# A change to a kernel

A Trainium2 kernel in raw Bass. Each change is traced through the code before it is run; then its result is given, and at the end why.

## The inputs

From the reference program:

~~~python
D_MODEL = 1024
BATCH = 1
SEQ = 1024
DEPTH = 2
DEC_BATCH = 8
DEC_SEQ = 8
PAST_LEN = 8192
PAGE_SIZE = 128
N_EVEN = (DEPTH + 1) // 2
N_ODD = DEPTH // 2
HEAD_DIM = 64
SB_HEADS = 8
SB_WIDTH = SB_HEADS * HEAD_DIM
SB_BLOCK = 128
SSM_WIDTH = D_MODEL // 2
SSM_GROUP = 16
SSM_GROUPS = SSM_WIDTH // SSM_GROUP
SSM_STATE = 64
DIL_PATTERNS = ((128, 1), (512, 4), (2048, 16))
DIL_HEADS = 4
DIL_WIDTH = DIL_HEADS * HEAD_DIM
DIL_BLOCK = 128
ML_HEADS = 4
ML_HEAD_DIM = 128
ML_WIDTH = ML_HEADS * ML_HEAD_DIM
ML_CHUNK = 64
D_FF = 4 * D_MODEL
ROPE_THETA = 10000.0
LN_EPS = 1e-5
DN_ALPHA = (2 * DEPTH) ** 0.25
DN_BETA = (8 * DEPTH) ** -0.25
EVEN_IN = 3 * SB_WIDTH + SSM_WIDTH
EVEN_OUT = SB_WIDTH + SSM_WIDTH
ODD_IN = 3 * len(DIL_PATTERNS) * DIL_WIDTH + 4 * ML_WIDTH + 2 * ML_HEADS
ODD_OUT = DIL_WIDTH + ML_WIDTH
kernel_name = "hybrid_sb_s5_dilated_mlstm_step"
~~~

The reference program's inputs, by name, type and shape:

~~~text
x_prompt: float32 [1, 1024, 1024]
x_sample: float32 [8, 8, 1024]
cache_sb_kv: float32 [1, 640, 128, 2, 8, 64]
state_ssm: float32 [1, 8, 2, 32, 64]
cache_dil0_kv: float32 [1, 8, 128, 2, 4, 64]
cache_dil1_kv: float32 [1, 8, 512, 2, 4, 64]
cache_dil2_kv: float32 [1, 8, 2048, 2, 4, 64]
state_mlstm_c: float32 [1, 8, 4, 128, 128]
state_mlstm_n: float32 [1, 8, 4, 128]
state_mlstm_m: float32 [1, 8, 4]
page_table: int32 [8, 64]
w_in_even: float32 [1, 1024, 2048]
w_out_even: float32 [1, 1024, 1024]
sb_bias: float32 [1, 8]
ssm_lambda_re: float32 [1, 32, 64]
ssm_lambda_im: float32 [1, 32, 64]
ssm_log_dt: float32 [1, 32]
ssm_b_re: float32 [1, 32, 64, 16]
ssm_b_im: float32 [1, 32, 64, 16]
ssm_c_re: float32 [1, 32, 16, 64]
ssm_c_im: float32 [1, 32, 16, 64]
ssm_d: float32 [1, 32, 16]
ssm_w_glu: float32 [1, 512, 512]
w_in_odd: float32 [1, 1024, 4360]
w_out_odd: float32 [1, 768, 1024]
mlstm_b_if: float32 [1, 2, 4]
ln_mix_g: float32 [2, 1024]
ln_mix_b: float32 [2, 1024]
ln_ffn_g: float32 [2, 1024]
ln_ffn_b: float32 [2, 1024]
ffn_w1: float32 [2, 1024, 4096]
ffn_w2: float32 [2, 4096, 1024]
~~~

## The kernel

This version passes the check below. Parts that the changes do not touch are left out, as marked.

~~~python
from contextlib import ExitStack
import numpy as np
import concourse.bass as bass
import concourse.mybir as mybir
F32 = mybir.dt.float32
I32 = mybir.dt.int32
F32R = mybir.dt.float32r
ALU = mybir.AluOpType
ACT = mybir.ActivationFunctionType
AX = mybir.AxisListType
P = 128
SEQ = 1024
DB, DS = 8, 8
NSMP = DB * DS
NT = SEQ + NSMP
D = 1024
KD = D // P
TT = 9
NTP = TT * P
N_SLICES = [(0, 512), (512, 512), (1024, NSMP)]
EPS = 1e-5
ALPHA = 4 ** 0.25
# ... lines 23 to 27 left out
def rows_of(t):
    return P if t < TT - 1 else NSMP
# ... lines 30 to 33 left out
        self.nc, self.io, self.ctx = nc, io, ctx
# ... lines 35 to 47 left out
    def sem(self, name):
        self.sems.append(self.nc.alloc_semaphore(name))
        return self.sems[-1]
    def late_sem(self, name, value):
        sem = self.nc.alloc_semaphore(name)
# ... lines 53 to 64 left out
class Ahead:
    def __init__(self, K, name, shape, source, side="right", at=None):
        self.K, self.source, self.ctx = K, source, ExitStack()
# ... lines 68 to 71 left out
        self.ready = K.nc.alloc_semaphore(name + "_ld")
# ... lines 73 to 83 left out
    def __init__(self, eng, sem, base=0):
        self.eng, self.sem, self.n, self.base = eng, sem, 0, base
# ... lines 86 to 93 left out
def turn_and_project(K, T, xH, xL, qT_at, uT_at):
    nc, io = K.nc, K.io
    w_in = io["w_in_even"][0].rearrange("(k p) n -> p k n", p=P)
    RING, PIECES, NB = 4, 4, 6
    PK = KD // PIECES
    with ExitStack() as ctx:
# ... lines 100 to 108 left out
        banks = [ctx.enter_context(nc.psum_tensor(f"pe_b{i}", [P, 512], F32)) for i in range(NB)]
        turn_b = [ctx.enter_context(nc.psum_tensor(f"pe_t{i}", [P, 4, P], F32)) for i in range(2)]
        x_loaded, w_loaded = [K.sem(f"pe_x{i}") for i in range(RING)], [K.sem(f"pe_w{i}") for i in range(4)]
        ident_loaded, turned, x_high, x_low, padded = (K.sem("pe_" + n) for n in ("id", "trn", "xh", "xl", "pad"))
        w_high, w_low, done, v_stored, const_set = (K.sem("pe_" + n) for n in ("wh", "wl", "done", "vst", "const"))
# ... lines 114 to 131 left out
        def high_weights(a, s):
            a.wait_ge(w_loaded[HOME[s]], 16 * NTH[s])
            for n in range(PIECES):
                source, high, _ = w_parts(s, n)
                a.activation(high, source, ACT.Copy).then_inc(w_high, 1)
        def low_weights(v, s):
            for n in range(PIECES):
                source, high, low = w_parts(s, n)
# ... lines 140 to 146 left out
        def low_tile(v, t):
            r = rows_of(t)
            for h in range(2):
                f, cols = slice(4 * h, 4 * h + 4), slice(t * P, t * P + r)
                v.wait_ge(x_high, 2 * t + h + 1)
                v.tensor_tensor(xL[:, f, cols], turn_b[h][:, :, 0:r], xH[:, f, cols].bitcast(F32), ALU.subtract).then_inc(x_low, 1)
        def copy(eng, which, run, split_tile, split_weights):
# ... lines 154 to 157 left out
            for i, u in enumerate(units):
                s, kind, f, n0, nn = u
# ... lines 160 to 178 left out
        with nc.Block() as block:
# ... lines 180 to 240 left out
            def _(pe):
# ... lines 242 to 251 left out
                for i, u in enumerate(units):
                    s, kind, f, n0, nn = u
                    if kind == "v" and s == 0:
                        pe.wait_ge(x_low, 2 * f + 2)
# ... lines 256 to 268 left out
                    else:
                        for k in range(KD):
                            if i == begin[s] and k % PK == 0:
                                pe.wait_ge(w_low, PIECES * s + k // PK + 1)
# ... lines 273 to 278 left out
def stick_prompt(K, T, I, space):
    nc, io = K.nc, K.io
    NB = SEQ // P
# ... lines 282 to 292 left out
        loaded, cleared, logits, left, read, summed, weights, turned, out_done, out_copied, kept = (
            K.sem("sp_" + n) for n in ("ld", "clr", "lg", "left", "read", "sum", "w", "trn", "od", "oc", "kept"))
# ... lines 295 to 453 left out
        self.K = K
# ... lines 455 to 466 left out
        io = self.K.io
# ... lines 468 to 490 left out
    nc, io = K.nc, K.io
# ... lines 492 to 744 left out
        self.K = K
# ... lines 746 to 751 left out
        io, ld = self.K.io, self.loaded
        flat = lambda n: io[n][0].rearrange("g p -> (g p)").rearrange("(j p) -> p j", p=P)
        with self.K.nc.allow_non_contiguous_dma(reason="small"):
# ... lines 755 to 762 left out
class SpaceFactors:
    def __init__(self, K, I, ctx):
        self.K, self.I = K, I
# ... lines 766 to 788 left out
    def vector(self, v):
# ... lines 790 to 803 left out
        v.sem_inc(self.lrdt_set, 1)
# ... lines 805 to 819 left out
        v.sem_inc(self.red_set, 1)
# ... lines 821 to 883 left out
def state_space(K, T, I, F):
    nc, io = K.nc, K.io
    uT = T["uT"]
    K.sems.append(I.loaded)
    with ExitStack() as ctx:
# ... lines 889 to 909 left out
        banks = [ctx.enter_context(nc.psum_tensor(f"s5_b{i}", [P, 512], F32)) for i in range(8)]
# ... lines 911 to 917 left out
        with nc.Block() as block:
# ... lines 919 to 943 left out
            def _(a):
# ... lines 945 to 961 left out
                a.sem_inc(S["h0"], 1)
# ... lines 963 to 978 left out
            def _(v):
# ... lines 980 to 989 left out
                for r, (x, y, op, sem) in enumerate(((0, 1, ALU.subtract, S["wr"]), (1, 0, ALU.add, S["wi"]))):
# ... lines 991 to 994 left out
                    v.sem_inc(sem, 1)
                def output_weights():
# ... lines 997 to 1007 left out
                    v.sem_inc(S["ca"], 1)
# ... lines 1009 to 1033 left out
                def back(q):
# ... lines 1035 to 1046 left out
                    v.sem_inc(S["Hn"], 1)
# ... lines 1048 to 1054 left out
                def sample_finals():
# ... lines 1056 to 1067 left out
                    v.sem_inc(S["fin"], 1)
# ... lines 1069 to 1074 left out
                v.sem_inc(S["lastr"], 1)
# ... lines 1076 to 1078 left out
                v.tensor_copy(outp[:, :, :], banks[7][0:SJ, 0:2 * P].rearrange("p (r s) -> p r s", r=2)).then_inc(S["osem"], 1)
                for q in range(4):
                    v.wait_ge(S["fturn"], 2 + q)
                    v.tensor_copy(outs[:, 4 * q:4 * q + 4, :], banks[3 if q % 2 else 7][0:2 * DB, :].rearrange("p (j s) -> p j s", j=4)).then_inc(S["osem"], 1)
# ... lines 1083 to 1172 left out
def gate_and_project(K, T, ahead):
    nc, io = K.nc, K.io
    GATES = [(0, 1), (1, 2), (3, 3), (6, 2)]
    NG = len(GATES)
    with ExitStack() as ctx:
        sb = lambda name, shape: ctx.enter_context(nc.sbuf_tensor("gp_" + name, shape, F32))
        wg, sq, y = sb("wg", [P, 4, 512]), sb("sq", [P, 4, NT]), sb("y", [P, 4, NT])
        banks = [ctx.enter_context(nc.psum_tensor(f"gp_b{i}", [P, 512], F32)) for i in range(8)]
# ... lines 1181 to 1185 left out
        with nc.Block() as block:
# ... lines 1187 to 1214 left out
            def _(a):
# ... lines 1216 to 1219 left out
                for i, (s, f) in enumerate(units):
# ... lines 1221 to 1223 left out
                    a.activation(sq[:, f, tokens(s)], banks[i % 8][:, 0:GATES[s][1] * NC], ACT.Sigmoid).then_inc(gates, 1)
            @block.tensor
            def _(pe):
                pe.wait_ge(ld, 16)
                for i, (s, f) in enumerate(units):
# ... lines 1229 to 1232 left out
                    for k in range(4):
                        mm = pe.matmul(banks[i % 8][:, 0:GATES[s][1] * NC], wg[:, k, f * P:(f + 1) * P], y[:, k, tokens(s)],
                                       start=(k == 0), stop=(k == 3))
                    mm.then_inc(done, 1)
def project_and_norm(K, tag, weights, kt, residual, gain, bias, high_part, low, ahead, given=None, high_w=None):
    nc, io = K.nc, K.io
    LAG = 2
    with ExitStack() as ctx:
        sb = lambda name, shape: ctx.enter_context(nc.sbuf_tensor(f"{tag}_{name}", shape, F32))
# ... lines 1242 to 1248 stand in the diff
        x_high, x_split, w_high, w_split = (K.sem(f"{tag}_{n}") for n in ("xh", "xs", "wh", "ws"))
        given_loaded = K.sem(f"{tag}_gg")
        x_loaded = [K.sem(f"{tag}_x{t}") for t in range(TT)]
        gb_loaded, done, added, steps, agg_ready, std_ready = (K.sem(f"{tag}_{n}") for n in ("gb", "dn", "ad", "dve", "agg", "std"))
        centred, scaled, normed, turned, high, split = (K.sem(f"{tag}_{n}") for n in ("cen", "scl", "nrm", "trn", "high", "low"))
        with nc.Block() as block:
            @block.sync
            def _(sp):
# ... lines 1257 to 1260 left out
                    for n in range(2):
                        sp.dma_start(given_gb[:, n, :], given[n].partition_broadcast(P)).then_inc(given_loaded, 16)
                sp.dma_start(gb[:, 0, :], gain.partition_broadcast(P)).then_inc(gb_loaded, 16)
                sp.dma_start(gb[:, 1, :], bias.partition_broadcast(P)).then_inc(gb_loaded, 16)
# ... lines 1265 to 1270 stand in the diff
            def _(pe):
                def project(t):
                    r = rows_of(t)
                    for c in range(2):
                        u = 2 * t + c
                        if u >= 4:
                            pe.wait_ge(added, u - 3)
                        ts, cs = slice(t * P, t * P + r), slice(c * 512, (c + 1) * 512)
                        if high_w and c == 0:
                            pe.wait_ge(x_split, t + 1)
                        for k in range(kt):
                            if high_w is None:
                                mm = pe.matmul(out_b[u % 4][0:r, :], K.xT[:, k, ts], w[:, k, cs], start=(k == 0), stop=(k == kt - 1))
                                continue
                            if t == 0:
                                pe.wait_ge(w_split, c * kt + k + 1)
                            parts = (low[:, k, ts], high_w.part(k)[:, cs]), (high_part[:, k, ts], high_w.part(k)[:, cs]), (low[:, k, ts], low_w[:, k, cs])
                            for n, (x, wk) in enumerate(parts):
                                mm = pe.matmul(out_b[u % 4][0:r, :], x, wk, start=(k == 0 and n == 0), stop=(k == kt - 1 and n == 2))
                        mm.then_inc(done, 1)
                def turn(t):
                    r = rows_of(t)
                    pe.wait_ge(normed, t + 1)
                    for h in range(2):
                        u = 2 * t + h
                        if u >= 4:
                            pe.wait_ge(split, u - 3)
                        for c in range(4):
                            f = (4 * h + c) * P
                            mm = pe.transpose(turn_b[u % 4][:, c, 0:r], K.x[0:r, t, f:f + P], K.ident[0:r, 0:r])
# ... lines 1301 to 1311 stand in the diff
                def add(t):
                    r = rows_of(t)
                    v.wait_ge(x_loaded[t], 16)
                    if given:
# ... lines 1316 to 1319 left out
                    for c in range(2):
                        cols = slice(c * 512, (c + 1) * 512)
                        v.wait_ge(done, 2 * t + c + 1)
                        v.scalar_tensor_tensor(K.x[0:r, t, cols], K.x[0:r, t, cols], ALPHA, out_b[(2 * t + c) % 4][0:r, :],
                                               ALU.mult, ALU.add).then_inc(added, 1)
                        v.wait_ge(added, 2 * t + c + 1)
# ... lines 1326 to 1335 left out
                def add_bias(t):
# ... lines 1337 to 1339 left out
                    v.wait_ge(scaled, t + 1)
                    v.tensor_tensor(K.x[0:r, t, :], K.x[0:r, t, :], gb[0:r, 1, :], ALU.add).then_inc(normed, 1)
                def split_low(t):
                    r = rows_of(t)
                    for h in range(2):
                        v.wait_ge(high, 2 * t + h + 1)
                        f, cols = slice(4 * h, 4 * h + 4), slice(t * P, t * P + r)
                        v.tensor_tensor(low[:, f, cols], turn_b[(2 * t + h) % 4][:, :, 0:r], high_part[:, f, cols].bitcast(F32),
                                        ALU.subtract).then_inc(split, 1)
                def low_tile(t):
                    ts = slice(t * P, t * P + rows_of(t))
                    v.wait_ge(x_high, t + 1)
                    v.tensor_tensor(high_part[:, 0:kt, ts], K.xT[:, 0:kt, ts], low[:, 0:kt, ts].bitcast(F32), ALU.subtract).then_inc(x_split, 1)
                def low_weights(c):
                    for k in range(kt):
                        cs = slice(c * 512, (c + 1) * 512)
                        v.wait_ge(w_high, c * kt + k + 1)
                        v.tensor_tensor(low_w[:, k, cs], w[:, k, cs], high_w.part(k)[:, cs].bitcast(F32), ALU.subtract).then_inc(w_split, 1)
# ... lines 1358 to 1375 left out
            def _(g):
                g.wait_ge(gb_loaded, 32)
                for t in range(TT):
                    r = rows_of(t)
                    g.wait_ge(centred, t + 1)
                    g.tensor_tensor(K.x[0:r, t, :], K.x[0:r, t, :], gb[0:r, 0, :], ALU.mult).then_inc(scaled, 1)
            @block.scalar
            def _(a):
                def high_tile(t):
                    ts = slice(t * P, t * P + rows_of(t))
                    a.activation(low[:, 0:kt, ts], K.xT[:, 0:kt, ts], ACT.Copy).then_inc(x_high, 1)
                if high_w:
                    high_tile(0)
                    a.wait_ge(weights.ready, 16)
                    for c in range(2):
                        for k in range(kt):
                            a.activation(high_w.part(k)[:, c * 512:(c + 1) * 512], w[:, k, c * 512:(c + 1) * 512], ACT.Copy).then_inc(w_high, 1)
                    high_tile(1)
                for t in range(TT + LAG):
# ... lines 1395 to 1400 left out
                    if t >= LAG:
                        s = t - LAG
                        r = rows_of(s)
                        for h in range(2):
                            u = 2 * s + h
                            a.wait_ge(turned, u + 1)
                            if h == 0:
                                a.wait_ge(done, 2 * s + 2)
                            a.activation(high_part[:, 4 * h:4 * h + 4, s * P:s * P + r], turn_b[u % 4][:, :, 0:r], ACT.Copy).then_inc(high, 1)
# ... lines 1410 to 1422 stand in the diff
    with ExitStack() as ctx:
        sb = lambda name, shape, dt=F32: ctx.enter_context(nc.sbuf_tensor(f"{tag}_{name}", shape, dt))
        raw, loaded = first_w1.w, first_w1.ready
        turn = ahead is not None
        w1h = [first_w1.high, sb("w1h_1", [P, KD, FC], F32R)]
        w1l1_at = next_left(nc)
        w1l = [first_w1.low, sb("w1l_1", [P, KD, FC], F32R)]
        w2h, w2l = (sb(n, [P, KF, D], F32R) for n in ("w2h", "w2l"))
        last_w2h, last_w2l = (nc.alloc_sbuf_tensor_at(f"{tag}_last_{n}", [P, KF, D], F32R, offset=at)
                              for n, at in (("w2h", first_w1.high_at), ("w2l", first_w1.low_at)))
        h = sb("h", [P, HSLOTS, THIRDS[0][1]])
        stats, agg = sb("stats", [P, TT, 2, 6]), sb("agg", [P, TT, 2])
        std, rstd, shift = (sb(n, [P, TT]) for n in ("std", "rstd", "shift"))
# ... lines 1436 to 1442 stand in the diff
        gb_loaded, steps_done, agg_ready, std_ready, shift_ready, normed, scaled_up, biased, turned, turn_kept, stored, first_stored = (
# ... lines 1444 to 1450 stand in the diff
            else:
                eng.wait_ge(normed, t + 1)
        def turned_to(t, k):
            return K.xT[:, k, t * P:t * P + rows_of(t)]
        w1_high, w2_high, w1_split, w2_split = (K.sem(f"{tag}_{n}") for n in ("w1h", "w2h", "w1s", "w2s"))
        def steps(body, last):
            def run(eng):
                body(0, 0)
                with eng.Fori(0, NFC // 2 - 1) as i:
                    body(i, 1)
                    body(i, 2)
                body(NFC // 2 - 1, 1)
                if last:
                    last(NFC // 2 - 1, 2)
            return run
        count = lambda i, c, per, extra=0: i * (2 * per) + (c * per + extra)
        first = lambda i, c: isinstance(i, int) and i == 0 and c == 0
        final = lambda i, c: isinstance(i, int) and 2 * i + c == NFC - 1
        with nc.Block() as block:
            @block.sync
            def _(sp):
                def load_w1(i, c):
                    sp.dma_start(raw[:, :].rearrange("p (k n) -> p k n", k=KD), w1d[:, :, bass.ds(i * (2 * FC) + c * FC, FC)]).then_inc(loaded, 16)
                def load_w2(i, c):
                    sp.dma_start(raw[:, :].rearrange("p (f n) -> p f n", f=KF),
                                 w2d[bass.ds(i * 2 + c, 1)].rearrange("a p f n -> p (a f) n")).then_inc(loaded, 16)
                def body(i, c):
# ... lines 1478 to 1488 stand in the diff
                    load_w2(i, c - 1)
                if turn:
                    with nc.allow_non_contiguous_dma(reason="small"):
                        for n, src in enumerate((gain, bias)):
                            sp.dma_start(gcol[:, n, :], src.rearrange("(k p) -> p k", p=P), allow_slow_non_contiguous=True).then_inc(gb_loaded, 16)
                steps(body, last)(sp)
                if not turn:
                    sp.wait_ge(up, NFC * UP)
                    for n, src in enumerate((gain, bias)):
                        sp.dma_start(gb[:, n, :], src.partition_broadcast(P)).then_inc(gb_loaded, 16)
                for t in range(TT):
# ... lines 1500 to 1504 left out
                    if turn and t == 6:
                        sp.wait_ge(first_stored, 16 * 4)
                        sp.wait_ge(turned, 2 * 4)
                        ahead.start(sp)
# ... lines 1509 to 1511 left out
            def _(pe):
                def products(out, pairs):
                    parts = [p for (ah, al), (bh, bl) in pairs for p in ((ah, bh), (ah, bl), (al, bh))]
                    for n, (a, b) in enumerate(parts):
                        mm = pe.matmul(out, a, b, start=(n == 0), stop=(n == len(parts) - 1))
                    return mm
                def go_up(i, c):
# ... lines 1519 to 1530 stand in the diff
                    pe.wait_ge(h_split, count(i, c, UP, UP))
                    for u in range(DOWN):
                        ts, cs = slice(u // 2 * P, (u // 2 + 1) * P), slice(u % 2 * 512, (u % 2 + 1) * 512)
                        pe.wait_ge(added, count(i, c, DOWN, u + 1))
                        bank = dn_b[(c * DOWN + u) % 4]
                        if u < DOWN - 2:
                            mm = products(bank[:, :], [((hh[:, s, k, ts], hl[:, s, k, ts]), (w2h[:, k, cs], w2l[:, k, cs])) for k in range(KF)])
                        else:
                            for n, (k, w) in enumerate((k, w) for k in range(KF) for w in (w2h, w2l)):
                                mm = pe.matmul(bank[:, :], hh[:, s, k, ts], w[:, k, cs], start=(n == 0), stop=(n == 2 * KF - 1))
                        mm.then_inc(down, 1)
                def part_of_sum(u, s):
                    high_w, low_w = ((w2h, w2l), (last_w2h, last_w2l))[s]
                    ts, cs = slice(u // 2 * P, (u // 2 + 1) * P), slice(u % 2 * 512, (u % 2 + 1) * 512)
                    bank = dn_b[u % 4]
                    if u >= DOWN - 2 and s == 0:
                        pe.matmul(bank[0:NSMP, :], K.ident[NSMP:P, NSMP:P], K.x[NSMP:P, TT - 1, cs], start=True, stop=False)
                    for k in range(KF):
                        if u < DOWN - 2:
                            out, high, low = bank[:, :], hh[:, s, k, ts], hl[:, s, k, ts]
                        else:
                            out, high, low = bank[0:NSMP, :], hh[:, s, k, SEQ:NT], hh[:, s, k, NT:NTP]
# ... lines 1553 to 1556 left out
                def go_down_twice():
                    FIRST = 4
                    pe.wait_ge(w2_split, NFC - 1)
                    for u in range(FIRST):
                        pe.wait_ge(added, PAIR * DOWN + u + 1)
                        part_of_sum(u, 0)
                    pe.wait_ge(w2_split, NFC)
                    pe.wait_ge(h_split, NFC * UP)
                    for u in range(DOWN):
                        if u >= FIRST:
                            pe.wait_ge(added, PAIR * DOWN + u + 1)
# ... lines 1568 to 1591 left out
            def _(a):
                def high_w1(i, c, nth):
                    a.wait_ge(loaded, nth)
                    a.activation(flat(w1h[c % 2][:, :, :]), raw[:, :], ACT.Copy).then_inc(w1_high, 1)
                def high_w2(i, c, nth):
                    a.wait_ge(loaded, nth)
                    a.wait_ge(down, count(i, c, DOWN))
                    a.activation(flat(w2h[:, :, :]), raw[:, :], ACT.Copy).then_inc(w2_high, 1)
                def high_last_w2():
                    a.wait_ge(loaded, 32 * NFC)
# ... lines 1602 to 1625 stand in the diff
                steps(body, None)(a)
                def keep_turned(t):
                    r = rows_of(t)
                    for q in range(2 if t < LATE else 1):
                        n = 2 * t + q
                        a.wait_ge(turned, n + 1)
                        for f in range(4):
                            k = 4 * q + f
                            ins = a.activation(turned_to(t, k), up_b[n % 4][:, f * P:f * P + r], ACT.Identity,
# ... lines 1635 to 1645 left out
                            a.activation(K.x[0:r, t, :], K.x[0:r, t, :], ACT.Identity, bias=shift[0:r, t:t + 1],
                                         scale=rstd[0:r, t:t + 1]).then_inc(normed_late if turn else normed, 1)
                    if turn and t >= LAG:
                        keep_turned(t - LAG)
            @block.gpsimd
# ... lines 1651 to 1657 stand in the diff
                        if n0 + nn > SEQ:
                            ins = low(hh[:, c % 2, f, NT:NTP], SEQ, NT, n0)
                        ins.then_inc(h_split, 1)
                steps(body, None)(g)
# ... lines 1662 to 1671 left out
            def _(v):
                def low_last_w2():
                    v.wait_ge(w2_high, NFC)
                    v.tensor_tensor(flat(last_w2l[:, :, :]), raw[:, :], flat(last_w2h[:, :, :]).bitcast(F32), ALU.subtract).then_inc(w2_split, 1)
                def low_w(high_done, low, high, done, i, c):
                    v.wait_ge(high_done, count(i, c, 1, 1))
                    v.tensor_tensor(flat(low[:, :, :]), raw[:, :], flat(high[:, :, :]).bitcast(F32), ALU.subtract).then_inc(done, 1)
                def add(i, c, units):
                    for u in units:
                        t, r, cs = u // 2, rows_of(u // 2) if isinstance(i, int) and 2 * i + c == PAIR else P, slice(u % 2 * 512, (u % 2 + 1) * 512)
                        v.wait_ge(down, count(i, c, DOWN, u + 1))
                        if u == 0:
# ... lines 1684 to 1706 stand in the diff
                    low_w(w1_high, w1l[(c + 1) % 2], w1h[(c + 1) % 2], w1_split, i, c + 1)
                    add(i, c - 1, range(DOWN // 2, DOWN))
                def last(i, c):
                    for t in range(TT + 1):
# ... lines 1711 to 1721 left out
                def statistics(t):
                    r = rows_of(t)
                    for q in range(2):
                        v.wait_ge(added, 4 + PAIR * DOWN + 2 * t + q + 1)
# ... lines 1726 to 1761 left out
def dilated_project(K, G, g, weights, ahead):
    nc, io = K.nc, K.io
# ... lines 1764 to 1767 left out
    with ExitStack() as ctx:
# ... lines 1769 to 1779 left out
        ld, qk_done, v_done, products, rotated, v_copied, turned, copied, v_stored, q_kept = (
# ... lines 1781 to 1783 left out
        x_high, x_split, w_high, w_split, v_high, v_split = (K.sem(tag + n) for n in ("xh", "xs", "wh", "ws", "vh", "vs2"))
        given = lambda t: K.xT[:, :, SEQ:NT] if t == TT - 1 else K.xT[:, :, tile_tokens(g, t)]
        out_p, out_s = io[f"dil{g}_prompt"][0, 0].rearrange("t c h d -> t c (h d)"), io[f"dil{g}_sample"][0].rearrange("b s c h d -> (b s) c (h d)")
        def stores(t):
            if t == TT - 1:
                return [(slice(0, NSMP), out_s[:, :, :])]
            first = SEQ - min(window, SEQ)
# ... lines 1791 to 1798 left out
        with nc.Block() as block:
# ... lines 1800 to 1814 left out
            def _(pe):
                def project(t):
                    r = rows_of(t)
                    pe.wait_ge(x_split, t + 1)
                    if t >= 2:
                        pe.wait_ge(products, t - 1)
                    for k in range(KD):
                        if t == 0:
                            pe.wait_ge(w_split, k + 1)
                        high, low = xh[:, t % 2, k, 0:r], xl[:, t % 2, k, 0:r]
# ... lines 1825 to 1831 left out
                    for k in range(KD):
                        high, low = xh[:, t % 2, k, 0:r], xl[:, t % 2, k, 0:r]
# ... lines 1834 to 1850 left out
            def _(v):
                def low_tile(t):
                    r = rows_of(t)
                    v.wait_ge(x_high, t + 1)
                    v.tensor_tensor(xl[:, t % 2, :, 0:r], given(t), xh[:, t % 2, :, 0:r].bitcast(F32), ALU.subtract).then_inc(x_split, 1)
                low_tile(0)
                for k in range(KD):
                    v.wait_ge(w_high, k + 1)
# ... lines 1859 to 1863 left out
                for t in range(TT):
# ... lines 1865 to 1874 left out
                    ins.then_inc(products, 1)
            @block.gpsimd
            def _(p):
                for t in range(TT):
                    r = rows_of(t)
                    p.wait_ge(products, t + 1)
# ... lines 1881 to 1892 left out
            def _(a):
                def high_tile(t):
# ... lines 1895 to 1897 left out
                    a.activation(xh[:, t % 2, :, 0:r], given(t), ACT.Copy).then_inc(x_high, 1)
                high_tile(0)
                a.wait_ge(weights.ready, 16)
                for k in range(KD):
                    a.activation(wh[:, k, :], w[:, k, :], ACT.Copy).then_inc(w_high, 1)
# ... lines 1903 to 1915 left out
def dilated_both(K, G, g, weights, ahead):
    nc, io = K.nc, K.io
# ... lines 1918 to 1923 left out
    before = [tile_tokens(g - 1, t).start >= tile_step(g - 1) for t in range(NTL)]
    with ExitStack() as ctx:
        sb = lambda name, shape: ctx.enter_context(nc.sbuf_tensor(tag + name, shape, F32))
        ps = lambda name, shape: ctx.enter_context(nc.psum_tensor(f"{tag}ps_{name}", shape, F32))
# ... lines 1928 to 1940 left out
        ld, qk_done, v_done, products, rotated, v_copied, turned, copied, v_stored, q_kept = (
# ... lines 1942 to 1946 left out
        x_high, x_split, w_high, w_split = (K.sem(tag + n) for n in ("xh", "xs", "wh", "ws"))
# ... lines 1948 to 1950 left out
        def stores(t):
            if t == TT - 1:
                return [(slice(0, NSMP), out_s[:, :, :])]
            first = SEQ - min(window, SEQ)
# ... lines 1955 to 1962 left out
        with nc.Block() as block:
# ... lines 1964 to 1980 left out
            def _(pe):
                def project_qk(t):
                    r = rows_of(t)
                    if t >= 2:
                        pe.wait_ge(products, t - 1)
                    pe.wait_ge(x_split, t + 1)
                    for k in range(KD):
                        if t == 0:
                            pe.wait_ge(w_split, k + 1)
                        high, low = xh[t % 2][:, k, 0:r], xl[t % 2][:, k, 0:r]
# ... lines 1991 to 2060 left out
            def _(v):
                step = Chain(v, dv)
                def rope_products(t):
# ... lines 2064 to 2071 left out
                    ins.then_inc(products, 1)
                def centre(u):
# ... lines 2074 to 2083 left out
                    v.sem_inc(m_ready, 1)
# ... lines 2085 to 2096 left out
                def low_tile(t):
                    r = rows_of(t)
                    v.wait_ge(x_high, t + 1)
                    v.tensor_tensor(xl[t % 2][:, :, 0:r], given(t), xh[t % 2][:, :, 0:r].bitcast(F32), ALU.subtract).then_inc(x_split, 1)
                low_tile(0)
                for k in range(KD):
                    v.wait_ge(w_high, k + 1)
# ... lines 2104 to 2116 left out
            def _(p):
                for t in range(TT):
                    r = rows_of(t)
                    p.wait_ge(products, t + 1)
# ... lines 2121 to 2132 left out
            def _(a):
# ... lines 2134 to 2163 left out
                def high_tile(t):
# ... lines 2165 to 2167 left out
                    a.activation(xh[t % 2][:, :, 0:r], given(t), ACT.Copy).then_inc(x_high, 1)
                high_tile(0)
                a.wait_ge(weights.ready, 16)
                for k in range(KD):
                    a.activation(wh[:, k, :], w[:, k, :], ACT.Copy).then_inc(w_high, 1)
# ... lines 2173 to 2190 left out
def last_prompt_and_rows(K, G, weights):
    nc, io = K.nc, K.io
# ... lines 2193 to 2199 left out
    with ExitStack() as ctx:
        sb = lambda name, shape: ctx.enter_context(nc.sbuf_tensor(tag + name, shape, F32))
        ps = lambda name, shape: ctx.enter_context(nc.psum_tensor(f"{tag}ps_{name}", shape, F32))
# ... lines 2203 to 2207 left out
        banks = [ps(f"r{i}", [P, 512]) for i in range(4)]
# ... lines 2209 to 2217 left out
        gs, before, end_m, ends, one, m_out, wo = (row(n, [MH, NSMP]) for n in ("gs", "bf", "em", "ends", "one", "mo", "wo"))
# ... lines 2219 to 2223 left out
        with nc.Block() as block:
# ... lines 2225 to 2305 left out
            def _(v):
                mine, step = Chain(v, own), Chain(v, dv)
                def centre(u):
# ... lines 2309 to 2318 left out
                    v.sem_inc(m_ready, 1)
# ... lines 2320 to 2351 left out
                def ends_of_chunks():
# ... lines 2353 to 2356 left out
                    v.sem_inc(st, 1)
# ... lines 2358 to 2438 left out
def dilated_combine(K, tag, oT, lse, cT, slices):
    nc, io = K.nc, K.io
    ntok = cT.shape[2]
    with ExitStack() as ctx:
# ... lines 2443 to 2445 left out
        banks = [ctx.enter_context(nc.psum_tensor(f"{tag}b{i}", [P, 512], F32)) for i in range(6)]
# ... lines 2447 to 2450 left out
        with nc.Block() as block:
# ... lines 2452 to 2456 left out
            def _(v):
# ... lines 2458 to 2480 left out
                for i, (pair, n0, nn) in enumerate(units):
# ... lines 2482 to 2488 left out
                    v.sem_inc(us, 1)
# ... lines 2490 to 2521 left out
def mlstm_project(K, G, first_slab):
    nc, io = K.nc, K.io
# ... lines 2524 to 2529 left out
    for s, (kind, _, half) in enumerate(SLABS):
# ... lines 2531 to 2539 left out
    early = min(i for i, u in enumerate(units) if u[1] == "kn")
    keys_done = max(i for i, u in enumerate(units) if u[1] == "k") + 1
    NB = 4
# ... lines 2543 to 2551 left out
    with ExitStack() as ctx:
        sb = lambda name, shape: ctx.enter_context(nc.sbuf_tensor("mp_" + name, shape, F32))
        slab = [first_slab.w, sb("w1", [P, KD, MSLAB])]
        w_loaded = [first_slab.ready, K.sem("mp_w1l")]
        banks = [ctx.enter_context(nc.psum_tensor(f"mp_b{i}", [P, 512], F32)) for i in range(NB)]
# ... lines 2557 to 2581 left out
        q_out, mask_ld, mult, red, pv = (K.sem("mp_" + n) for n in ("qo", "mk", "mu", "red", "pv"))
        k_ld, v_ld, q_ld = ([K.sem(f"mp_{n}{i}") for i in range(2)] for n in ("kl", "vl", "ql"))
        raw, centred, exps, scaled, logs, lse_set, turned, l_turned, probs, lse_out, new_out, new_kept, fin, dv = (
            K.sem("mp_" + n) for n in ("raw", "cen", "exp", "scl", "log", "lse", "trn", "ltr", "prb", "lo", "no", "nk", "fin", "dv"))
        cleared, rows_ld, zeroed, masked, gathered = (K.sem("mp_" + n) for n in ("clr", "rld", "zero", "msk", "gat"))
        with nc.Block() as block:
# ... lines 2588 to 2632 left out
            def _(pe):
# ... lines 2634 to 2670 left out
                def turn(g):
                    pe.wait_ge(scaled, g + 1)
# ... lines 2673 to 2687 left out
                def values(g, pair):
                    first, C = DB * g + 2 * pair, per_class[g]
# ... lines 2690 to 2722 left out
            def _(a):
# ... lines 2724 to 2742 left out
                def exponents(g):
# ... lines 2744 to 2747 left out
                    a.wait_ge(scaled, g + 1)
                    a.activation(l[:, :], l[:, :], ACT.Ln).then_inc(logs, 1)
                def keep_probabilities(g):
# ... lines 2751 to 2754 left out
                    C = per_class[g]
# ... lines 2756 to 2798 left out
            def _(v):
# ... lines 2800 to 2819 left out
                def scale(g):
                    v.wait_ge(exps, g + 1)
                    step(v.reciprocal(rl[:, :], l[:, :]))
                    v.tensor_tensor(z[:, :, :], z[:, :, :], wide(rl[:, :], NK), ALU.mult).then_inc(scaled, 1)
# ... lines 2824 to 2857 left out
def mlstm_states(K, G, ahead):
    nc, io = K.nc, K.io
# ... lines 2860 to 2869 left out
    with ExitStack() as ctx:
# ... lines 2871 to 2875 left out
        cs, ns, sns = (nc.alloc_sbuf_tensor_at(name, shape, F32, offset=kept_at + 4 * at) for name, shape, at in (
# ... lines 2877 to 2885 left out
        bank = lambda name, shape: ctx.enter_context(nc.psum_tensor(name, shape, F32))
# ... lines 2887 to 2897 left out
        s_ld, tin, cin, s_sc, ms_, s_ex, s_pr, s_nd, ur, s_hr, s_ht, s_hc, pre, to, co, s_sto, nin, kr, pd = (
            K.sem("ms_" + n) for n in ("ld", "tin", "cin", "sc", "ms", "ex", "pr", "nd", "ur", "hr", "ht", "hc", "pre",
                                       "to", "co", "sto", "nin", "kr", "pd"))
        qz, wsr, nTr, nk, nTd = (K.sem("ms_" + n) for n in ("qz", "wsr", "nTr", "nk", "nTd"))
        cl, st = [K.sem("ms_cl0"), K.sem("ms_cl1")], [K.late_sem(f"ms_st{i}", 32) for i in range(2)]
        with nc.Block() as block:
            @block.sync
            def _(sp):
# ... lines 2906 to 2940 left out
                sp.dma_start(io["mlstm_n_prompt"][0, 0], ns[:, :]).then_inc(sto, 16)
# ... lines 2942 to 3088 left out
            def _(v):
# ... lines 3090 to 3164 left out
                v.sem_inc(nTd, 1)
                v.wait_ge(c_done, 2)
                v.tensor_copy(cs[:, :, :], s_b[:, :, :]).then_inc(fin, 1)
                v.tensor_copy(ns[:, :], h_b[0:MH, :]).then_inc(fin, 1)
# ... lines 3169 to 3226 left out
def program(nc, io):
    with ExitStack() as ctx:
        K = Kernel(nc, io, ctx)
        with ExitStack() as even:
# ... lines 3231 to 3235 left out
            with ExitStack() as attn:
# ... lines 3237 to 3248 left out
                layer = ctx.enter_context(ExitStack())
# ... lines 3250 to 3261 left out
            high, low = K.high_xT("xH0"), ffn.enter_context(nc.sbuf_tensor("xL0", [P, KD, NT], F32R))
            w1 = first_w1(K, 0)
            with nc.sbuf_tensor("po0_wh1", [P, 4, D], F32R) as second:
# ... lines 3265 to 3295 left out
            G["split"] = {1: {"wh": outs + 2 * tile, "wl": w1_at, "xh": (rest, sums + tile), "xl": (kept_at, sums + 2 * tile)},
                          2: {"wh": w1_at, "wl": w2_at, "xh": (outs + 4 * tile, sums + 2 * tile), "xl": (outs + 5 * tile, kept_at)}}
# ... lines 3298 to 3330 left out
        high, low = K.high_xT("xH1"), layer.enter_context(nc.sbuf_tensor("xL1", [P, KD, NT], F32R))
        w1 = first_w1(K, 1)
        with ExitStack() as split:
            high_w = HighWeights(po1_at, *(split.enter_context(nc.sbuf_tensor(f"po1_wh{i}", [P, 3, D], F32R)) for i in range(2)))
            project_and_norm(K, "po1", weights, 6, x_spill, io["ln_mix_g"][1], io["ln_mix_b"][1], high[:, :, :], low[:, :, :], w1,
# ... lines 3336 to 3339 left out
        feed_forward(K, "f1", 1, high[:, :, :], low[:, :, :], w1, io["ln_ffn_g"][1], io["ln_ffn_b"][1], outs)
        w1.close()
class FirstChunk(Ahead):
    def __init__(self, K, layer):
        super().__init__(K, f"w1_{layer}", [P, KD * FC], K.io["ffn_w1"][layer].rearrange("(k p) n -> p k n", p=P)[:, :, 0:FC], side="left")
        self.high_at = next_left(K.nc)
# ... lines 3346 to 3352 stand in the diff
    def set_low(self, v):
        v.wait_ge(self.high_set, 1)
        v.tensor_tensor(self.low[:, :, :].rearrange("p k n -> p (k n)"), self.w[:, :],
                        self.high[:, :, :].rearrange("p k n -> p (k n)").bitcast(F32), ALU.subtract).then_inc(self.low_set, 1)
def first_w1(K, layer):
    return FirstChunk(K, layer)
def group_weights(K, g, at=None):
# ... lines 3360 to 3362 left out
_INS = ["x_prompt", "x_sample", "cache_sb_kv", "state_ssm", "cache_dil0_kv", "cache_dil1_kv", "cache_dil2_kv",
# ... lines 3364 to 3366 left out
        "ffn_w1", "ffn_w2"]
# ... lines 3368 to 3390 left out
    for g, (_, dil) in enumerate(WINDOWS):
# ... lines 3392 to 3402 left out
    for _, dil in WINDOWS:
# ... lines 3404 to 3426 left out
    arrays, io = {}, {}
# ... lines 3428 to 3430 left out
        io[name] = nc.dram_tensor(f"in_{name}", a.shape, _mybir.dt.from_np(a.dtype), kind="ExternalInput").ap()
    for name, a in constants().items():
        arrays[name] = a
        io[name] = nc.dram_tensor(name, a.shape, _mybir.dt.from_np(a.dtype), kind="ExternalInput").ap()
    for name, shape in _OUTS:
        io[name] = nc.dram_tensor(f"out_{name}", shape, _mybir.dt.float32, kind="ExternalOutput").ap()
# ... lines 3437 to 3439 left out
~~~

## The check

Each version is built for the chip and then run in the instruction-level simulator with its race detector on. The run must end, and the outputs must be finite and agree with the reference within bounds. A version can fail by a data race, a semaphore race, a deadlock, NaN or inf, wrong values, a read of memory that it has not written, or a refusal by the build. The simulator fills memory that was never written with NaN and refuses most reads of bytes that still belong to an earlier tile.

## Change 1, to the kernel above

~~~diff
--- before.py
+++ after.py
@@ -1242,7 +1242,7 @@
         w = weights.w
         gb, given_gb = sb("gb", [P, 2, D]), sb("ggb", [P, 2, D]) if given else None
         stats, agg, std, rstd = sb("stats", [P, TT, 2, 6]), sb("agg", [P, TT, 2]), sb("std", [P, TT]), sb("rstd", [P, TT])
-        out_b = [ctx.enter_context(nc.psum_tensor(f"{tag}_b{i}", [P, 512], F32)) for i in range(4)]
+        out_b = ahead.banks
         turn_b = [ctx.enter_context(nc.psum_tensor(f"{tag}_t{i}", [P, 4, P], F32)) for i in range(4)]
         if high_w:
             low_w = nc.alloc_sbuf_tensor_at(tag + "_wl", [P, kt, D], F32R, offset=high_w.raw_at)
@@ -1265,6 +1265,7 @@
                 for t in range(1, TT):
                     load(t)
                 ahead.start(sp)
+                ahead.second(sp)
                 for sem, value in K.late:
                     sp.wait_ge(sem, value)
             @block.tensor
@@ -1301,11 +1302,23 @@
                         mm.then_inc(turned, 1)
                 if high_w is None:
                     pe.wait_ge(weights.ready, 16)
+                def early(u):
+                    n0, nn = THIRDS[u // KF]
+                    pe.wait_ge(split, 2 * -(-(n0 + nn) // P))
+                    pe.wait_ge(added, 2 * TT - 3 + u)
+                    unit_of_up(pe, out_b[(u + 2) % 4], u, ahead.high, ahead.low, high_part, low).then_inc(ahead.early, 1)
                 for t in range(TT + LAG):
                     if t < TT:
                         project(t)
                     if t >= LAG:
                         turn(t - LAG)
+                    if t == TT - 1:
+                        pe.wait_ge(ahead.low_set, 1)
+                        early(0)
+                        early(1)
+                    if t == TT:
+                        early(2)
+                early(3)
             @block.vector
             def _(v):
                 step = Chain(v, steps)
@@ -1410,13 +1423,21 @@
                     if t == 5:
                         ahead.set_high(a)
 FC = 256
+KF = FC // P
+EARLY_UNITS = 4
 NFC = 4 * D // FC
 THIRDS = [(0, 364), (364, 364), (728, 360)]
+def unit_of_up(pe, bank, u, w_high, w_low, xH, xL):
+    (n0, nn), fs = THIRDS[u // KF], slice(u % KF * P, (u % KF + 1) * P)
+    for k in range(KD):
+        x_high, x_low = xH[:, k, n0:n0 + nn], xL[:, k, n0:n0 + nn]
+        for n, (w, x) in enumerate(((w_high, x_high), (w_high, x_low), (w_low, x_high))):
+            mm = pe.matmul(bank[:, 0:nn], w[:, k, fs], x, start=(k == 0 and n == 0), stop=(k == KD - 1 and n == 2))
+    return mm
 def feed_forward(K, tag, layer, xH, xL, first_w1, gain, bias, rows, ahead=None):
     nc, io = K.nc, K.io
     w1d = io["ffn_w1"][layer].rearrange("(k p) n -> p k n", p=P)
     w2d = io["ffn_w2"][layer].rearrange("(c f p) n -> c p f n", f=FC // P, p=P)
-    KF = FC // P
     UP, DOWN = KF * 3, 2 * TT
     flat = lambda ap: ap.rearrange("p a b -> p (a b)")
     HSLOTS = 3
@@ -1436,7 +1457,7 @@
         gcol = sb("gcol", [P, 2, KD])
         gb = nc.alloc_sbuf_tensor_at(tag + "_gb", [P, 2, D], F32, offset=w1l1_at)
         hh, hl = sb("hh", [P, 2, KF, NTP], F32R), sb("hl", [P, 2, KF, SEQ], F32R)
-        up_b = [ctx.enter_context(nc.psum_tensor(f"{tag}_u{i}", [P, 512], F32)) for i in range(4)]
+        up_b = first_w1.banks[2:] + first_w1.banks[:2]
         dn_b = [ctx.enter_context(nc.psum_tensor(f"{tag}_d{i}", [P, 512], F32)) for i in range(4)]
         up, relu, squared, h_high, h_split, down, added, scaled = (
             K.sem(f"{tag}_{n}") for n in ("up", "relu", "sq", "hh", "hl", "dn", "add", "scl"))
@@ -1444,7 +1465,7 @@
             K.sem(f"{tag}_{n}") for n in ("gb", "dve", "agg", "std", "shf", "nrm", "gn", "bi", "trn", "tk", "sto", "sto0"))
         normed_late, late_kept = K.sem(f"{tag}_nl"), K.sem(f"{tag}_tl")
         LAG, LATE = 2, TT - 2
-        EARLY, PAIR = 2, NFC - 2
+        AFTER, PAIR = 3, NFC - 2
         def wait_normed(eng, t):
             if turn and t >= LATE:
                 eng.wait_ge(normed_late, t - LATE + 1)
@@ -1478,11 +1499,8 @@
                     if not first(i, c):
                         sp.wait_ge(w1_split, count(i, c, 1, 1))
                         load_w2(i, c - 1)
-                    if not final(i, c):
-                        if first(i, c):
-                            sp.wait_ge(w1_split, 1)
-                        else:
-                            sp.wait_ge(w2_split, count(i, c, 1))
+                    if not first(i, c) and not final(i, c):
+                        sp.wait_ge(w2_split, count(i, c, 1))
                         load_w1(i, c + 1)
                 def last(i, c):
                     sp.wait_ge(w2_split, count(i, c, 1, -1))
@@ -1519,12 +1537,11 @@
                     s = c % 2
                     pe.wait_ge(w1_split, count(i, c, 1, 1))
                     for u in range(UP):
-                        f, (n0, nn) = u // 3, THIRDS[u % 3]
-                        if not (first(i, c) and u < 4):
-                            pe.wait_ge(relu, count(i, c, UP, u - 3))
-                        fs, ns = slice(f * P, (f + 1) * P), slice(n0, n0 + nn)
-                        products(up_b[(c * UP + u) % 4][:, 0:nn],
-                                 [((w1h[s][:, k, fs], w1l[s][:, k, fs]), (xH[:, k, ns], xL[:, k, ns])) for k in range(KD)]).then_inc(up, 1)
+                        if first(i, c) and u < EARLY_UNITS:
+                            pe.sem_inc(up, 1)
+                            continue
+                        pe.wait_ge(relu, count(i, c, UP, u - 3))
+                        unit_of_up(pe, up_b[(c * UP + u) % 4], u, w1h[s], w1l[s], xH, xL).then_inc(up, 1)
                 def go_down(i, c):
                     s = c % 2
                     pe.wait_ge(w2_split, count(i, c, 1, 1))
@@ -1602,24 +1619,26 @@
                     a.activation(flat(last_w2h[:, :, :]), raw[:, :], ACT.Copy).then_inc(w2_high, 1)
                 a.sem_inc(w1_high, 1)
                 def body(i, c):
-                    if not first(i, c):
+                    if first(i, c):
+                        high_w1(i, c + 1, count(i, c, 32, 32))
+                    else:
                         high_w2(i, c - 1, count(i, c, 32, 16))
                     for u in range(UP + 1):
                         if u < UP:
-                            nn = THIRDS[u % 3][1]
+                            nn = THIRDS[u // KF][1]
+                            if first(i, c) and u < EARLY_UNITS:
+                                a.wait_ge(first_w1.early, u + 1)
                             a.wait_ge(up, count(i, c, UP, u + 1))
                             if not (first(i, c) and u < HSLOTS):
                                 a.wait_ge(h_split, count(i, c, UP, u + 1 - HSLOTS))
                             a.activation(h[:, u % HSLOTS, 0:nn], up_b[(c * UP + u) % 4][:, 0:nn], ACT.Relu).then_inc(relu, 1)
                         if u >= 1:
-                            f, (n0, nn) = (u - 1) // 3, THIRDS[(u - 1) % 3]
+                            f, (n0, nn) = (u - 1) % KF, THIRDS[(u - 1) // KF]
                             a.wait_ge(squared, count(i, c, UP, u))
                             if u == 1 and not first(i, c):
                                 a.wait_ge(down, count(i, c - 1, DOWN))
                             a.activation(hh[:, c % 2, f, n0:n0 + nn], h[:, (u - 1) % HSLOTS, 0:nn], ACT.Copy).then_inc(h_high, 1)
-                        if u == EARLY and first(i, c):
-                            high_w1(i, c + 1, count(i, c, 32, 32))
-                        if u == EARLY + 1 and final(i, c):
+                        if u == AFTER and final(i, c):
                             high_last_w2()
                     if not first(i, c) and not final(i, c):
                         high_w1(i, c + 1, count(i, c, 32, 32))
@@ -1651,7 +1670,7 @@
             def _(g):
                 def body(i, c):
                     for u in range(UP):
-                        f, (n0, nn) = u // 3, THIRDS[u % 3]
+                        f, (n0, nn) = u % KF, THIRDS[u // KF]
                         g.wait_ge(h_high, count(i, c, UP, u + 1))
                         low = lambda dst, n0, n1, at: g.tensor_tensor(dst, h[:, u % HSLOTS, n0 - at:n1 - at], hh[:, c % 2, f, n0:n1].bitcast(F32), ALU.subtract)
                         ins = low(hl[:, c % 2, f, n0:min(n0 + nn, SEQ)], n0, min(n0 + nn, SEQ), n0)
@@ -1684,23 +1703,26 @@
                             v.wait_ge(added, count(i, c, DOWN, 4))
                         v.tensor_tensor(K.x[0:r, t, cs], K.x[0:r, t, cs], dn_b[(c * DOWN + u) % 4][0:r, :], ALU.add).then_inc(added, 1)
                 v.sem_inc(w1_split, 1)
-                v.memset(K.x[NSMP:P, TT - 1, :], 0.0).then_inc(scaled, 1)
-                for t in range(TT):
-                    r = rows_of(t)
-                    v.tensor_scalar(K.x[0:r, t, :], K.x[0:r, t, :], ALPHA, None, ALU.mult).then_inc(scaled, 1)
-                v.wait_ge(scaled, TT + 1)
-                v.sem_inc(added, 4)
+                def scale_rows():
+                    v.memset(K.x[NSMP:P, TT - 1, :], 0.0).then_inc(scaled, 1)
+                    for t in range(TT):
+                        r = rows_of(t)
+                        v.tensor_scalar(K.x[0:r, t, :], K.x[0:r, t, :], ALPHA, None, ALU.mult).then_inc(scaled, 1)
+                    v.wait_ge(scaled, TT + 1)
+                    v.sem_inc(added, 4)
                 def body(i, c):
-                    if not first(i, c):
+                    if first(i, c):
+                        low_w(w1_high, w1l[(c + 1) % 2], w1h[(c + 1) % 2], w1_split, i, c + 1)
+                    else:
                         low_w(w2_high, w2l, w2h, w2_split, i, c - 1)
                     for u in range(UP):
-                        x = h[:, u % HSLOTS, 0:THIRDS[u % 3][1]]
+                        x = h[:, u % HSLOTS, 0:THIRDS[u // KF][1]]
                         v.wait_ge(relu, count(i, c, UP, u + 1))
                         v.tensor_tensor(x, x, x, ALU.mult).then_inc(squared, 1)
-                        if u == EARLY and first(i, c):
-                            low_w(w1_high, w1l[(c + 1) % 2], w1h[(c + 1) % 2], w1_split, i, c + 1)
-                        if u == EARLY + 1 and final(i, c):
+                        if u == AFTER and final(i, c):
                             low_last_w2()
+                    if first(i, c):
+                        scale_rows()
                     if first(i, c) or final(i, c):
                         return
                     add(i, c - 1, range(DOWN // 2))
@@ -3346,7 +3368,12 @@
         self.high = self.ctx.enter_context(K.nc.sbuf_tensor(f"w1h_{layer}", [P, KD, FC], F32R, side="left"))
         self.low_at = next_left(K.nc)
         self.low = self.ctx.enter_context(K.nc.sbuf_tensor(f"w1l_{layer}", [P, KD, FC], F32R, side="left"))
-        self.high_set, self.low_set = K.sem(f"w1h_{layer}"), K.sem(f"w1l_{layer}")
+        self.high_set, self.low_set, self.early = K.sem(f"w1h_{layer}"), K.sem(f"w1l_{layer}"), K.sem(f"w1e_{layer}")
+        self.banks = [self.ctx.enter_context(K.nc.psum_tensor(f"up{layer}_{i}", [P, 512], F32)) for i in range(4)]
+        self.next_source = K.io["ffn_w1"][layer].rearrange("(k p) n -> p k n", p=P)[:, :, FC:2 * FC]
+    def second(self, sp):
+        sp.wait_ge(self.low_set, 1)
+        sp.dma_start(self.w[:, :].rearrange("p (k n) -> p k n", k=KD), self.next_source).then_inc(self.ready, 16)
     def set_high(self, a):
         a.wait_ge(self.ready, 16)
         a.activation(self.high[:, :, :].rearrange("p k n -> p (k n)"), self.w[:, :], ACT.Copy).then_inc(self.high_set, 1)
~~~

### Trace

1. Hunks in order.
- `out_b = ahead.banks`: the four PSUM banks now belong to FirstChunk.
- `ahead.second(sp)`: DMA of w1 chunk 1 into `w`, waits `low_set`, increments `ready`.
- `early(u)`: four up units on PE in project_and_norm; `split`, `added`, `low_set`, `early`; bank `(u + 2) % 4`.
- `KF`, `EARLY_UNITS`, `unit_of_up`: unit order becomes third `u // KF`, feature block `u % KF`.
- `up_b`: `banks` rotated by two.
- `EARLY` becomes `AFTER = 3`.
- SP body: the first load_w1 is removed.
- `go_up`: `pe.sem_inc(up, 1)` for the first four units; wait on `relu` otherwise.
- ACT body: `high_w1` moved to the top; wait on `early`; new indices.
- GpSimd body: new indices.
- DVE body: `low_w` moved to the top; `scale_rows` moved after the first up loop.
- FirstChunk: `early`, `banks`, `next_source`, `second`.

2. PSUM count. project_and_norm: 4 `banks` plus 4 `turn_b` of [P, 4, P] fp32 (2 KiB each) gives 8. feed_forward: 4 `banks` plus 4 `dn_b` gives 8. `w1 = first_w1(K, 0)` and `first_w1(K, 1)` stand just before the project_and_norm phases; `w1.close()` follows f1. The close of layer 0's `w1` is left out. A unit output is at most 364 fp32 columns, inside one bank.

3. `split` wait in `early`. KF = 2. u = 0, 1: n0 + nn = 364, ceil(364/128) = 3, wait 6. u = 2, 3: 728, ceil = 6, wait 12. `split_low(t)` increments twice per tile, so 6 covers tokens 0 to 383 and 12 covers 0 to 767. Each `split` increment follows `v.wait_ge(high, 2 * t + h + 1)`, so `high_part` is written too. With `high_w`, `low` first holds the high half of xT; `split_low` overwrites it after ACT's `a.wait_ge(done, 2 * s + 2)`. The columns read by `early` are final.

4. Banks in `early`. `project` unit u uses `out_b[u % 4]`: units 14, 15, 16, 17 use banks 2, 3, 0, 1. `early(0)` writes bank 2 after `added >= 15` (unit 14 read), `early(1)` bank 3 after 16, `early(2)` bank 0 after 17, `early(3)` bank 1 after 18. Each is the last use of that bank. Does anything read the bank after `added`? The line after `v.wait_ge(added, 2 * t + c + 1)` is left out; the printed reader is the `scalar_tensor_tensor` that increments `added`. `up_b[0..3]` = banks 2, 3, 0, 1, so `up_b[u % 4]` for u = 0..3 is what `early(u)` wrote. `start` on the first matmul clears the written-bits of that bank alone.

5. Can PE stall in `early`? At t = 8 PE has issued `project(8)` and `turn(6)`. It needs `low_set`, `split` 6, `added` 15 and 16, that is `add(7)`, which needs `done` 16, already issued. At t = 9, after `turn(7)`: `split` 12 (`split_low(5)`, needs `turn(5)`), `added` 17 (`add(8)`, needs `project(8)`). A cycle needs DVE to place `set_low` or `add(8)` behind a `split_low` that needs `turn(7)` or `turn(8)`. `ahead.set_high(a)` is at ACT's t = 5. The DVE loop order and the place of `set_low` are left out. Among printed lines, `turn(8)` needs `normed` 9, hence `add(8)`, so `add(8)` precedes `split_low(8)` in any passing order.

6. `second(sp)`. It overwrites `w` after `low_set >= 1`; `set_low` is the last reader of `w` and follows `high_set`, so both readers are complete. `ready` goes 16 to 32. The first load is complete before the second is issued (`set_high` waited 16), so no two DMAs share the count in flight. SP blocks on `low_set`; of SP's own instructions `set_low` needs `ahead.start(sp)`, issued one line earlier, and all `load(t)` precede it.

7. `loaded` in feed_forward. `high_w1(0, 1, count(0, 0, 32, 32))` waits 32, the value `second` brings. c = 1, i = 0: SP waits `w1_split` 2, loads w2 (48); `high_w2` waits count(0, 1, 32, 16) = 48. Then `w2_split` 1, load_w1 (64), `high_w1` waits 64. The removed `sp.wait_ge(w1_split, 1)` is replaced by `low_set`. `first_w1.ready` comes from `alloc_semaphore` and was already carried over the block at 16. `low_w` for w1 waits `w1_high` count(0, 1, 1, 1) = 2: `a.sem_inc(w1_high, 1)` plus the activation. `w1h[1]`, `w1l[1]` are written there before go_up(0, 1), which waits `w1_split` 2.

8. `up`. PE issues four `pe.sem_inc(up, 1)`, then units 4 and 5 bring 5 and 6; the total per chunk stays UP = 6. Could a `sem_inc` stand for unfinished matmuls? The Trainium skill, "PSUM — Partial Sum Buffer", warns that a sequencer increment does not signal completion. ACT does not lean on it: `a.wait_ge(first_w1.early, u + 1)` waits an increment attached to the last matmul of the unit. Value 5 can only come after the four sequencer increments, which are issued before unit 4's matmuls. Unit 4 writes `up_b[0]` after `relu >= 1`, unit 5 `up_b[1]` after 2. Chunk c = 1, u = 0: bank 6 % 4 = 2, `relu >= 3`, unit 2 read. Last chunk: the same formula.

9. Does `early` survive into the next block? It is made by `K.sem`, like `low_set`, which appends to `K.sems`; `ready` is not. Where `K.sems` is cleared is left out. If it is cleared at the end of project_and_norm, `a.wait_ge(first_w1.early, 1)` in feed_forward never passes: PE increments `early` only in the earlier block, and the `sem_inc(up)` replaces the matmuls there. Printed evidence: `late_sem` and `Ahead.ready` use `alloc_semaphore` directly, and `state_space` does `K.sems.append(I.loaded)` at its start for a semaphore filled earlier, while `a.sem_inc(w1_high, 1)` and `v.sem_inc(w1_split, 1)` stand in for `high_set` and `low_set` in feed_forward. All three patterns fit `K.sems` holding phase-local semaphores only; among the printed lines, `early` is the one `K.sem` semaphore waited across phases.

10. Unit reorder. ACT writes `hh[:, c % 2, f, n0:n0 + nn]` with f = (u - 1) % 2, third (u - 1) // 2; GpSimd and the square use the same mapping; `unit_of_up` uses `u % KF * P`. Units 4, 5 have n0 + nn = 1088 > SEQ and write `hh[..., NT:NTP]` for f = 0, 1. The products are the same three as in `products`. `go_down` waits all UP splits.

11. `scale_rows`. K.x is read by `add` only from c = 1 on DVE, after `v.wait_ge(scaled, TT + 1)`. `added` 4 now arrives after the six squares of chunk 0, which wait for nothing of `added` or `down`; go_down(0, 0) waits `added` 1 afterwards. No cycle forms. `AFTER` = 3 equals the old `EARLY + 1`.

12. Weighing. Banks, counts and indices close. The open point is step 9: `early` is registered in `K.sems` in one phase and waited in the next, where no increment is issued. The clearing line is left out, but the printed code treats such semaphores as not surviving a phase. If it is cleared, ACT stalls at u = 0 of chunk 0 on every schedule, with PE waiting on `relu`. A hang in the first feed_forward is the forecast; a pass follows if `early` keeps its 4.

Verdict before the run: it deadlocks (chance of passing: 42 in 100).

### Result

The version passed the check. It also gave the right result on a Trainium2 chip.

## Why change 1 passed

A near version read memory that it had not written, or went out of bounds:

~~~text
RuntimeError: Attempt to read data for psum tensor f0_u2 (id: 51) accessed memory that's potentially conflicting with
  - po0_b2 (line 1245, 
~~~

From that version to this one:

~~~diff
--- before.py
+++ after.py
@@ -1243,5 +1243,5 @@
         gb, given_gb = sb("gb", [P, 2, D]), sb("ggb", [P, 2, D]) if given else None
         stats, agg, std, rstd = sb("stats", [P, TT, 2, 6]), sb("agg", [P, TT, 2]), sb("std", [P, TT]), sb("rstd", [P, TT])
-        out_b = [ctx.enter_context(nc.psum_tensor(f"{tag}_b{i}", [P, 512], F32)) for i in range(4)]
+        out_b = ahead.banks
         turn_b = [ctx.enter_context(nc.psum_tensor(f"{tag}_t{i}", [P, 4, P], F32)) for i in range(4)]
         if high_w:
@@ -1458,6 +1458,5 @@
         gb = nc.alloc_sbuf_tensor_at(tag + "_gb", [P, 2, D], F32, offset=w1l1_at)
         hh, hl = sb("hh", [P, 2, KF, NTP], F32R), sb("hl", [P, 2, KF, SEQ], F32R)
-        up_b = [ctx.enter_context(nc.psum_tensor(f"{tag}_u{i}", [P, 512], F32)) for i in range(4)]
-        up_b = up_b[2:] + up_b[:2]
+        up_b = first_w1.banks[2:] + first_w1.banks[:2]
         dn_b = [ctx.enter_context(nc.psum_tensor(f"{tag}_d{i}", [P, 512], F32)) for i in range(4)]
         up, relu, squared, h_high, h_split, down, added, scaled = (
@@ -3371,4 +3370,5 @@
         self.low = self.ctx.enter_context(K.nc.sbuf_tensor(f"w1l_{layer}", [P, KD, FC], F32R, side="left"))
         self.high_set, self.low_set, self.early = K.sem(f"w1h_{layer}"), K.sem(f"w1l_{layer}"), K.sem(f"w1e_{layer}")
+        self.banks = [self.ctx.enter_context(K.nc.psum_tensor(f"up{layer}_{i}", [P, 512], F32)) for i in range(4)]
         self.next_source = K.io["ffn_w1"][layer].rearrange("(k p) n -> p k n", p=P)[:, :, FC:2 * FC]
     def second(self, sp):
~~~

The place most likely to break is the hand-over of four matmul results across the phase boundary. `early(u)` writes them in project_and_norm, and ACT reads them in feed_forward as `up_b[(c * UP + u) % 4]`, where PE issues only `pe.sem_inc(up, 1)` for those units.

The deciding rule is the checker's, stated in the check and the message: for most reads, the bytes read must have been written under the same tensor. In the near version `early` wrote `po0_b*`, and feed_forward allocated fresh `f0_u*` tensors. After `up_b[2:] + up_b[:2]`, `up_b[0]` was `f0_u2`, and `early(0)` wrote `out_b[2]`, which was `po0_b2`. The message names that pair. The first printed access to `f0_u2` is the Relu at u = 0, since unit 4 writes `up_b[0]` only after `relu` reaches 1. In the kernel before the change, go_up wrote each `up_b` bank itself before the Relu read it.

Here `self.banks` lives in FirstChunk's `ctx`, and both `out_b = ahead.banks` and `up_b = first_w1.banks[2:] + first_w1.banks[:2]` name it. Units 0 to 3 map to banks 2, 3, 0, 1 on both sides. `a.wait_ge(first_w1.early, u + 1)` orders the read after the unit's last matmul. The near version on a chip: not run.

The trace in hindsight. Steps 2 to 8, 10 and 11 recount correctly, and step 4 matched writer and reader banks. Step 9 went wrong: "All three patterns fit `K.sems` holding phase-local semaphores only", and step 12 turned that into the forecast while admitting "The clearing line is left out". The code that releases `K.sems` is not printed, so no printed line produces a hang; the assumption was that a lost value of `early` follows from membership in `K.sems`, and it was never checked. The three patterns are circumstantial. With every printed bank, count and index closed, the forecast should have been a pass, naming the Relu read of `up_b` as the riskiest access, closed by the shared `self.banks` and the wait on `early`. The run ended, so that wait did not block; why the unprinted lines allow it remains unshown. Step 4 checked bank numbers but did not state that one tensor must carry both write and read.

To carry over. When matmuls are moved into an earlier phase and their PSUM results are read in a later one, check that writer and reader name the same tensor, allocated over both phases, with matching bank indices and an order between them, here a wait on an increment attached to the last matmul. A suspicion that needs unprinted semaphore clean-up code does not outrank printed lines that close.
